# Last output block of the second down projection: packed high/low weights, wide matmuls and a two-part residual

A Trainium2 kernel in raw Bass, reviewed for correctness before it was run.

## The reference

~~~python
import math
import jax, jax.numpy as jnp
from jax import lax
import numpy as np
D_MODEL = 1024
BATCH = 1
SEQ = 512
DEPTH = 2
CHUNK = 64
N_MIXERS = 4
Q_BLOCK = 128
EPS = 1e-6
NEG_INF = -1e30
CONV_WIDTH = 3
MLA_HEADS = 16
MLA_Q_LORA = 256
MLA_KV_LORA = 256
MLA_NOPE = 64
MLA_ROPE = 32
MLA_V = 64
ROPE_THETA = 10000.0
GMLP_BLOCK = 128
GMLP_HALF = 2 * D_MODEL
GMLP_GROUPS = 8
GMLP_GC = GMLP_HALF // GMLP_GROUPS
SWA_WINDOW = 128
WIN_CHUNKS = SWA_WINDOW // CHUNK
WIN_KEYS = WIN_CHUNKS * CHUNK
SWA_Q_HEADS = 16
SWA_KV_HEADS = 4
SWA_GROUP = SWA_Q_HEADS // SWA_KV_HEADS
SWA_HD = 64
REL_BUCKETS = 32
REL_MAX_DIST = 128
FFN_HIDDEN = ((8 * D_MODEL + 3 * 256 - 1) // (3 * 256)) * 256
kernel_name = "hybrid_chunk_causal_interleaved_trunk"
def n_layers_of(m):
    return len(range(m, DEPTH, N_MIXERS))
def rms_norm(x, g):
    xf = x.astype(jnp.float32)
    y = xf * lax.rsqrt(jnp.mean(xf * xf, axis=-1, keepdims=True) + EPS)
    return (y * g.astype(jnp.float32)).astype(x.dtype)
def layer_norm(x, g, b):
    xf = x.astype(jnp.float32)
    mu = jnp.mean(xf, axis=-1, keepdims=True)
    xc = xf - mu
    y = xc * lax.rsqrt(jnp.mean(xc * xc, axis=-1, keepdims=True) + EPS)
    return (y * g.astype(jnp.float32) + b.astype(jnp.float32)).astype(x.dtype)
def rope_tables(seq, dim):
    inv = ROPE_THETA ** (-jnp.arange(0, dim, 2, dtype=jnp.float32) / dim)
    ang = jnp.arange(seq, dtype=jnp.float32)[:, None] * inv[None, :]
    return jnp.cos(ang), jnp.sin(ang)
def apply_rope(x, cos, sin):
    x1, x2 = jnp.split(x.astype(jnp.float32), 2, axis=-1)
    return jnp.concatenate([x1 * cos - x2 * sin, x2 * cos + x1 * sin], axis=-1).astype(x.dtype)
def t5_bucket(rel):
    half = REL_BUCKETS // 2
    max_exact = half // 2
    ret = jnp.where(rel > 0, half, 0)
    n = jnp.abs(rel)
    nf = jnp.maximum(n, 1).astype(jnp.float32)
    large = max_exact + (jnp.log(nf / max_exact) / math.log(REL_MAX_DIST / max_exact)
                         * (half - max_exact)).astype(jnp.int32)
    large = jnp.minimum(large, half - 1)
    return ret + jnp.where(n < max_exact, n, large)
def short_conv_mixer(h, w_in, conv_w, w_out):
    b_gate, c_gate, xt = jnp.split(h @ w_in, 3, axis=-1)
    z = c_gate * xt
    conv = lax.conv_general_dilated(
        z, conv_w[:, None, :], window_strides=(1,), padding=[(CONV_WIDTH - 1, 0)],
        dimension_numbers=('NWC', 'WIO', 'NWC'), feature_group_count=D_MODEL)
    return (b_gate * conv) @ w_out
def mla_mixer(h, w_dq, q_g, w_uq, w_dkv, kv_g, w_ukv, w_o):
    bsz, s, _ = h.shape
    cq = rms_norm(h @ w_dq, q_g)
    q = (cq @ w_uq).reshape(bsz, s, MLA_HEADS, MLA_NOPE + MLA_ROPE)
    q_nope, q_rope = q[..., :MLA_NOPE], q[..., MLA_NOPE:]
    ckv = h @ w_dkv
    c_kv = rms_norm(ckv[..., :MLA_KV_LORA], kv_g)
    kv = (c_kv @ w_ukv).reshape(bsz, s, MLA_HEADS, MLA_NOPE + MLA_V)
    k_nope, v = kv[..., :MLA_NOPE], kv[..., MLA_NOPE:]
    cos, sin = rope_tables(s, MLA_ROPE)
    q_rope = apply_rope(q_rope, cos[:, None, :], sin[:, None, :])
    k_rope = apply_rope(ckv[..., MLA_KV_LORA:], cos, sin)
    scale = (MLA_NOPE + MLA_ROPE) ** -0.5
    pos = jnp.arange(s)
    outs = []
    for j in range(s // Q_BLOCK):
        q0, q1 = j * Q_BLOCK, (j + 1) * Q_BLOCK
        kend = q1
        logits = (jnp.einsum('bqhd,bkhd->bhqk', q_nope[:, q0:q1], k_nope[:, :kend])
                  + jnp.einsum('bqhr,bkr->bhqk', q_rope[:, q0:q1], k_rope[:, :kend]))
        logits = logits.astype(jnp.float32) * scale
        mask = (pos[None, :kend] // CHUNK) <= (pos[q0:q1, None] // CHUNK)
        logits = jnp.where(mask[None, None], logits, NEG_INF)
        p = jax.nn.softmax(logits, axis=-1).astype(v.dtype)
        outs.append(jnp.einsum('bhqk,bkhd->bqhd', p, v[:, :kend]))
    o = jnp.concatenate(outs, axis=1).reshape(bsz, s, MLA_HEADS * MLA_V)
    return o @ w_o
def gmlp_mixer(h, w_in, ln_g, ln_b, w_s, b_s, w_out):
    bsz, s, _ = h.shape
    uv = jax.nn.gelu(h @ w_in)
    u, v = uv[..., :GMLP_HALF], uv[..., GMLP_HALF:]
    v = layer_norm(v, ln_g, ln_b)
    v = v.reshape(bsz, s // GMLP_BLOCK, GMLP_BLOCK, GMLP_GROUPS, GMLP_GC)
    t = jnp.arange(GMLP_BLOCK)
    mask = (t[None, :] // CHUNK) <= (t[:, None] // CHUNK)
    ws = jnp.where(mask[None], w_s, jnp.zeros_like(w_s))
    z = jnp.einsum('gts,bnsgc->bntgc', ws, v) + b_s.T[None, None, :, :, None]
    return (u * z.reshape(bsz, s, GMLP_HALF)) @ w_out
def window_keys(t):
    nc = t.shape[1]
    tp = jnp.concatenate([jnp.zeros_like(t[:, :WIN_CHUNKS - 1]), t], axis=1)
    return jnp.concatenate([tp[:, w:w + nc] for w in range(WIN_CHUNKS)], axis=2)
def swa_sink_mixer(h, w_qkv, sinks, w_o, rel_bias):
    bsz, s, _ = h.shape
    nc = s // CHUNK
    qkv = h @ w_qkv
    qw, kvw = SWA_Q_HEADS * SWA_HD, SWA_KV_HEADS * SWA_HD
    q = qkv[..., :qw].reshape(bsz, nc, CHUNK, SWA_KV_HEADS, SWA_GROUP, SWA_HD)
    k = qkv[..., qw:qw + kvw].reshape(bsz, nc, CHUNK, SWA_KV_HEADS, SWA_HD)
    v = qkv[..., qw + kvw:].reshape(bsz, nc, CHUNK, SWA_KV_HEADS, SWA_HD)
    kw, vw = window_keys(k), window_keys(v)
    logits = jnp.einsum('bcqhgd,bckhd->bchgqk', q, kw).astype(jnp.float32) * SWA_HD ** -0.5
    qi = jnp.arange(CHUNK)
    kj = jnp.arange(WIN_KEYS)
    rel = kj[None, :] - (WIN_CHUNKS - 1) * CHUNK - qi[:, None]
    bias = rel_bias[t5_bucket(rel)].astype(jnp.float32)
    bias = bias.transpose(2, 0, 1).reshape(SWA_KV_HEADS, SWA_GROUP, CHUNK, WIN_KEYS)
    logits = logits + bias[None, None]
    key_chunk = jnp.arange(nc)[:, None] - (WIN_CHUNKS - 1) + kj[None, :] // CHUNK
    valid = key_chunk >= 0
    logits = jnp.where(valid[None, :, None, None, None, :], logits, NEG_INF)
    sink = jnp.broadcast_to(
        sinks.astype(jnp.float32).reshape(SWA_KV_HEADS, SWA_GROUP)[None, None, :, :, None, None],
        logits.shape[:-1] + (1,))
    p = jax.nn.softmax(jnp.concatenate([logits, sink], axis=-1), axis=-1)[..., :-1]
    o = jnp.einsum('bchgqk,bckhd->bcqhgd', p.astype(vw.dtype), vw)
    return o.reshape(bsz, s, qw) @ w_o
def swiglu_ffn(h, w_gate, w_up, w_down):
    return (jax.nn.silu(h @ w_gate) * (h @ w_up)) @ w_down
def setup_inputs(seed: int = 0) -> dict:
    key = jax.random.key(seed)
    ks = iter(jax.random.split(key, 40))
    f32 = jnp.float32
    def w(shape, fan_in):
        return jax.random.normal(next(ks), shape, f32) * fan_in ** -0.5
    def gain(shape):
        return 1.0 + 0.05 * jax.random.normal(next(ks), shape, f32)
    na, nb, ncm, nd = (n_layers_of(m) for m in range(N_MIXERS))
    d = D_MODEL
    return {
        "x": jax.random.normal(next(ks), (BATCH, SEQ, d), f32),
        "norm_mix_g": gain((DEPTH, d)),
        "norm_ffn_g": gain((DEPTH, d)),
        "ffn_w_gate": w((DEPTH, d, FFN_HIDDEN), d),
        "ffn_w_up": w((DEPTH, d, FFN_HIDDEN), d),
        "ffn_w_down": w((DEPTH, FFN_HIDDEN, d), FFN_HIDDEN),
        "final_norm_g": gain((d,)),
        "rel_bias": 0.5 * jax.random.normal(next(ks), (REL_BUCKETS, SWA_Q_HEADS), f32),
        "conv_w_in": w((na, d, 3 * d), d),
        "conv_w": w((na, CONV_WIDTH, d), CONV_WIDTH),
        "conv_w_out": w((na, d, d), d),
        "mla_w_dq": w((nb, d, MLA_Q_LORA), d),
        "mla_q_norm_g": gain((nb, MLA_Q_LORA)),
        "mla_w_uq": w((nb, MLA_Q_LORA, MLA_HEADS * (MLA_NOPE + MLA_ROPE)), MLA_Q_LORA),
        "mla_w_dkv": w((nb, d, MLA_KV_LORA + MLA_ROPE), d),
        "mla_kv_norm_g": gain((nb, MLA_KV_LORA)),
        "mla_w_ukv": w((nb, MLA_KV_LORA, MLA_HEADS * (MLA_NOPE + MLA_V)), MLA_KV_LORA),
        "mla_w_o": w((nb, MLA_HEADS * MLA_V, d), MLA_HEADS * MLA_V),
        "gmlp_w_in": w((ncm, d, 2 * GMLP_HALF), d),
        "gmlp_ln_g": gain((ncm, GMLP_HALF)),
        "gmlp_ln_b": 0.02 * jax.random.normal(next(ks), (ncm, GMLP_HALF), f32),
        "gmlp_w_s": w((ncm, GMLP_GROUPS, GMLP_BLOCK, GMLP_BLOCK), GMLP_BLOCK),
        "gmlp_b_s": gain((ncm, GMLP_GROUPS, GMLP_BLOCK)),
        "gmlp_w_out": w((ncm, GMLP_HALF, d), GMLP_HALF),
        "swa_w_qkv": w((nd, d, (SWA_Q_HEADS + 2 * SWA_KV_HEADS) * SWA_HD), d),
        "swa_sinks": jax.random.normal(next(ks), (nd, SWA_Q_HEADS), f32),
        "swa_w_o": w((nd, SWA_Q_HEADS * SWA_HD, d), SWA_Q_HEADS * SWA_HD),
    }
def reference(x, norm_mix_g, norm_ffn_g, ffn_w_gate, ffn_w_up, ffn_w_down, final_norm_g,
              rel_bias, conv_w_in, conv_w, conv_w_out, mla_w_dq, mla_q_norm_g, mla_w_uq,
              mla_w_dkv, mla_kv_norm_g, mla_w_ukv, mla_w_o, gmlp_w_in, gmlp_ln_g, gmlp_ln_b,
              gmlp_w_s, gmlp_b_s, gmlp_w_out, swa_w_qkv, swa_sinks, swa_w_o):
    for i in range(DEPTH):
        m, j = i % N_MIXERS, i // N_MIXERS
        h = rms_norm(x, norm_mix_g[i])
        if m == 0:
            y = short_conv_mixer(h, conv_w_in[j], conv_w[j], conv_w_out[j])
        elif m == 1:
            y = mla_mixer(h, mla_w_dq[j], mla_q_norm_g[j], mla_w_uq[j], mla_w_dkv[j],
                          mla_kv_norm_g[j], mla_w_ukv[j], mla_w_o[j])
        elif m == 2:
            y = gmlp_mixer(h, gmlp_w_in[j], gmlp_ln_g[j], gmlp_ln_b[j], gmlp_w_s[j],
                           gmlp_b_s[j], gmlp_w_out[j])
        else:
            y = swa_sink_mixer(h, swa_w_qkv[j], swa_sinks[j], swa_w_o[j], rel_bias)
        x = x + y
        h = rms_norm(x, norm_ffn_g[i])
        x = x + swiglu_ffn(h, ffn_w_gate[i], ffn_w_up[i], ffn_w_down[i])
    return rms_norm(x, final_norm_g)
_drawn_inputs = setup_inputs
def setup_inputs(seed=0):
    import zlib
    import numpy as np
    out = dict(_drawn_inputs(seed))
    spreads = {}
    factors = {'mla_q_norm_g': 8.0, 'mla_kv_norm_g': 8.0}
    for name, (base, spread) in spreads.items():
        noise = np.random.default_rng([zlib.crc32(name.encode()), seed]).standard_normal(out[name].shape)
        drawn = base * np.exp(spread * noise) if base else spread * noise
        out[name] = __import__('jax').numpy.asarray(drawn.astype(out[name].dtype))
    for name, factor in factors.items():
        out[name] = (out[name] * factor).astype(out[name].dtype)
    return out
~~~

## The kernel before

This version passed the check below.

Parts that the change does not touch are left out, as marked.

~~~python
from contextlib import ExitStack
import concourse.bass as bass
from concourse import mybir
F32 = mybir.dt.float32
F32R = mybir.dt.float32r
ACT = mybir.ActivationFunctionType
ALU = mybir.AluOpType
ds = bass.ds
P = 128
EPS = 1e-6
X_BANK, X_BANKS = 3, 4
STAT_BANK = 7
OPS = 7
X_OF = [0, 1, 2, 3, 5, 4, 6]
def make_plan():
    shape = {
        "conv_in": (3, 8, [0, 1, 2], 3, [0, 1, 2]),
        "conv_out": (4, 2, [0, 1, 2, 3], 4, [0, 1, 2, 3]),
        "down0": (8, 4, [0, 1, 2, 3] * 2, 2, [0, 1]),
        "latent": (5, 1, [0, 1, 2, 3, 0], 5, [0, 1, 2, 3, 4]),
        "kv_up": (4, 1, [2, 3, 0, 1], 0, []),
        "q_up": (4, 1, [2, 3, 0, 1], 0, []),
# ... lines 23 to 54 left out
def trunk_kernel(nc, w, consts, out):
    x_dram = w["x"].rearrange("b s d -> (b s) d")
    out_dram = out.rearrange("b s d -> (b s) d")
    S, D = x_dram.shape
    F = w["ffn_w_gate"].shape[2]
    DC = D // P
    FC = F // P
    TB = S // P
    HEADS, NOPE, ROPE, VD = 16, 64, 32, 64
    QK = NOPE + ROPE
    HALF = ROPE // 2
    LORA = w["mla_w_dq"].shape[2]
    LC = LORA // P
    SCALE = float(QK) ** -0.5
    PAIRS = HEADS // 2
    GROUP = 4
    GROUPS = HEADS // GROUP
# ... lines 72 to 75 left out
    DOWN = [(sum(quarter[:q]), quarter[q]) for q in range(4)]
# ... lines 77 to 82 left out
    G_ROWS = at
    L_OFF = [P * j * (j + 1) // 2 for j in range(TB)]
    L_COLS = L_OFF[-1] + TB * P
    PT_OFF = {0: 0, 1: 512, 3: 896, 2: 1024}
    with ExitStack() as ctx:
        cursor = [0]
        ARENA = 207 * 1024
        arena = ctx.enter_context(nc.sbuf_tensor("arena", [P, ARENA // 4], F32))
        base = nc.sbuf_base - ARENA
        def place(name, dims, dt, offset=None):
            size = 4
            for n in dims[1:]:
                size *= n
            size = -(-size // 32) * 32
            if offset is None:
                offset = cursor[0]
                cursor[0] += size
            assert offset + size <= ARENA
            return nc.alloc_sbuf_tensor_at(name, dims, dt, offset=base + offset), offset, offset + size
        xT, _, _ = place("xT", [P, DC, S], F32)
        hid_lo, HL, HL_END = place("hid_lo", [P, FC, S], F32R)
        hid_hi, HID, HID_END = place("hid_hi", [P, FC, S], F32R)
        xg_hi, XG, _ = place("xg_hi", [P, DC, S], F32R)
        xg_lo, _, XG_END = place("xg_lo", [P, DC, S], F32R)
        wgt_hi, WH, _ = place("wgt_hi", [P, 4, 1024], F32R)
        wgt_lo, WL, _ = place("wgt_lo", [P, 4, 1024], F32R)
        raw, RAW, _ = place("raw", [P, 4, 1024], F32)
        inv, INV, _ = place("inv", [P, S], F32)
        sq, SQ, _ = place("sq", [P, S], F32)
        sq_sum, SQ_SUM, _ = place("sq_sum", [P, S], F32)
        ident_t, _, _ = place("ident", [P, P], F32)
        ident = ident_t[:, :]
        mean_r, _, _ = place("mean", [P, P], F32R)
        mean = mean_r[:, :].bitcast(F32)
        sum_hi, _, _ = place("sum_hi", [P, S], F32R, SQ)
        sum_lo, _, _ = place("sum_lo", [P, S], F32R, SQ_SUM)
        gain, _, _ = place("gain", [P, G_ROWS], F32)
        small, _, _ = place("small", [P, 64], F32)
        _, TMP, TMP_END = place("tmp_region", [P, 3848], F32)
        c_r, _, e = place("c_r", [P, S], F32, TMP)
        x_r, _, e = place("x_r", [P, S], F32, e)
        z, _, e = place("z", [P, S + 2], F32, e)
        cv, _, e = place("cv", [P, S], F32, e)
        y, _, e = place("y", [P, S], F32, e)
        N = S // 2
        x_op, _, e = place("x_op", [P, 2, DC // 2, OPS, N], F32R, XG_END - 8 * DC // 2 * OPS * N)
        x_op_hi, x_op_lo = x_op[:, 0], x_op[:, 1]
# ... lines 130 to 155 left out
        LAT = DC
        FREE_HI, FREE_LO = HID + (LAT + 2 * LC) * S * 4, HL + (LAT + 2 * LC) * S * 4
# ... lines 158 to 160 left out
        q_odd, _, _ = place("q_odd", [P, PAIRS, S], F32, HL)
        q_Ts = [q_even, q_odd]
        v_nat, _, e = place("v_nat", [P, TB, HEADS * VD], F32, FREE_HI)
        mask, _, e = place("mask", [P, S], F32, e)
        q_sin, _, e = place("q_sin", [P, S], F32, e)
        assert e <= HID_END
        prob, _, e = place("prob", [P, 2, L_COLS], F32, FREE_LO)
        c_kv, _, e2 = place("c_kv", [P, LC, S], F32, e)
        c_q, _, e2 = place("c_q", [P, LC, S], F32, e2)
        q_cos, _, e2 = place("q_cos", [P, S], F32, e2)
        assert e2 <= HL_END
        k_own, _, e2 = place("k_own", [P, S], F32, FREE_LO)
        k_other, _, e2 = place("k_other", [P, S], F32, e2)
        assert e2 <= e
        q_turned, _, _ = place("q_turned", [P, 2, 2, S], F32, TMP)
        prob_T, _, e = place("prob_T", [P, 1, L_COLS], F32, e)
        prob_T2, _, e3 = place("prob_T2", [P, 1, L_COLS], F32, TMP + (5 * S + 8) * 4)
        prob_Ts = [prob_T, prob_T2]
        assert e <= HL_END and e3 <= TMP_END
        o_nat, _, e = place("o_nat", [P, TB, D], F32, XG)
        LW = 2 * P
        ext_hi, _, e = place("ext_hi", [P, 6, LW], F32R, e)
        ext_lo, _, e = place("ext_lo", [P, 6, LW], F32R, e)
        gain_row, _, e = place("gain_row", [P, LW], F32, e)
        assert e <= XG_END
        o_chunk, _, e = place("o_chunk", [P, 2, S], F32, TMP)
        low, sums, rec = (small[:, 8 * n:8 * n + 8].rearrange("p (b j) -> p b j", b=2) for n in range(3))
        root_c, inv_c = small[:, 32:32 + TB], small[:, 40:40 + TB]
        inv_col, part_c, ss = small[:, 0:TB], small[:, 8:8 + TB], small[:, 16:16 + TB]
        part_sum = small[:, 24:24 + TB]
        ps = ctx.enter_context(nc.psum_tensor("ps", [P, 8, 512], F32))
        def sem(name):
            return ctx.enter_context(nc.semaphore(name))
        ident_in, tables_in, mix_in, gain_in = sem("ident_in"), sem("tables_in"), sem("mix_in"), sem("gain_in")
        x_in = [sem(f"x_in{c}") for c in range(4)]
        raw_in = [sem(f"raw_in{s}") for s in range(4)]
        w_hi, w_lo, w_used = sem("w_hi"), sem("w_lo"), sem("w_used")
        front_hi, front_lo = sem("front_hi"), sem("front_lo")
        mean_set, z_pad, gain_turned, gain_ready = sem("mean_set"), sem("z_pad"), sem("gain_turned"), sem("gain_ready")
        x_turned, x_copied, sq_other, sq_rest = sem("x_turned"), sem("x_copied"), sem("sq_other"), sem("sq_rest")
        tile_free = sem("tile_free")
        x_hi, x_lo = sem("x_hi"), sem("x_lo")
        sq_zero, sq_new, sq_added = sem("sq_zero"), sem("sq_new"), sem("sq_added")
        sum_hi_done, sum_lo_done = sem("sum_hi_done"), sem("sum_lo_done")
        stat_done, root_done, inv_done = sem("stat_done"), sem("root_done"), sem("inv_done")
        conv_step, y_new, y_hi, y_lo = sem("conv_step"), sem("y_new"), sem("y_hi"), sem("y_lo")
        block_done, x_last, ss_done = sem("block_done"), sem("x_last"), sem("ss_done")
        part_summed, inv_spread, inv_picked = sem("part_summed"), sem("inv_spread"), sem("inv_picked")
        gain_row_in, part_done, last_gained = sem("gain_row_in"), sem("part_done"), sem("last_gained")
        h_new, h_hi, h_lo = sem("h_new"), sem("h_hi"), sem("h_lo")
        xg_new, t_new, x_op_split, x_op_done = sem("xg_new"), sem("t_new"), sem("x_op_split"), sem("x_op_done")
        pair_in = [sem("pair_in_gate"), sem("pair_in_up")]
        sum_done, sum_ve, op_hi, op_lo, op_used = sem("sum_done"), sem("sum_ve"), sem("op_hi"), sem("op_lo"), sem("op_used")
        s1_done, s1_read, w_u3_done, c12_done = sem("s1_done"), sem("s1_read"), sem("w_u3_done"), sem("c12_done")
        c11_done, u2_done = sem("c11_done"), sem("u2_done")
        set_read, gate_new, act_done, res_new = sem("set_read"), sem("gate_new"), sem("act_done"), sem("res_new")
        rope_step, k_rope_done = sem("rope_step"), sem("k_rope_done")
        lat_sq, lat_added, ms_done, lat_scaled = sem("lat_sq"), sem("lat_added"), sem("ms_done"), sem("lat_scaled")
        log_done, lat_eps_done = sem("log_done"), sem("lat_eps_done")
        lat_hi, lat_lo = sem("lat_hi"), sem("lat_lo")
        k_prod, k_out, v_prod, v_out = sem("k_prod"), sem("k_out"), sem("v_prod"), sem("v_out")
        k_rope_in, q_tables_in = sem("k_rope_in"), sem("q_tables_in")
        q_prod, q_nope, q_rot = sem("q_prod"), sem("q_nope"), sem("q_rot")
        q_rope_in = [sem(f"q_rope_in{pair}") for pair in range(PAIRS)]
        s_prod, s_read, exp_done = sem("s_prod"), sem("s_read"), sem("exp_done")
        rec_done, p_ready, p_turned = sem("rec_done"), sem("p_ready"), sem("p_turned")
        pt_front, pt_back, pv_done = sem("pt_front"), sem("pt_back"), sem("pv_done")
        o_hi, o_lo = sem("o_hi"), sem("o_lo")
        inv_ready = sem("inv_ready")
        out_scaled, out_turned, out_nat, stored = (sem(n) for n in ("out_scaled", "out_turned", "out_nat", "stored"))
        out_final = [sem("out_final_ve"), sem("out_final_sc")]
        passed = {e.engine: sem(f"passed_{n}") for n, e in (("sp", nc.sync), ("pool", nc.gpsimd), ("dve", nc.vector))}
        def wait(eng, semaphore, value):
            if isinstance(value, int) and value <= 0:
                return
            eng.wait_ge(semaphore, value)
# ... lines 237 to 242 left out
        conv_in, conv_out = chunked(w["conv_w_in"][0]), chunked(w["conv_w_out"][0])
        w_dq, w_uq = chunked(w["mla_w_dq"][0]), chunked(w["mla_w_uq"][0])
        w_dkv, w_ukv, w_o = chunked(w["mla_w_dkv"][0]), chunked(w["mla_w_ukv"][0]), chunked(w["mla_w_o"][0])
        gates = [chunked(w["ffn_w_gate"][l]) for l in range(2)]
        ups = [chunked(w["ffn_w_up"][l]) for l in range(2)]
        downs = [chunked(w["ffn_w_down"][l]) for l in range(2)]
        def down_place(i, u):
            if isinstance(i, int) and i == 0:
                return u // 2, u % 2
            return u % 4, u // 4
        FRONT = 384
        LAST = [(0, 4), (4, 2), (6, 4), (10, 4), (14, 4), (18, 4)]
        def last_home(part, ext, u):
            c0, n = LAST[u]
            if u < 2:
                return ext[:, c0:c0 + n, :].rearrange("p c m -> p (c m)")
            return part[:, u - 2, 0:n * LW]
        def last_chunk(part, ext, c):
            if c < 6:
                return ext[:, c, :]
            return part[:, (c - 6) // 4, (c - 6) % 4 * LW:((c - 6) % 4 + 1) * LW]
        def source(name, i, u):
            if name == "last":
                c0, n = LAST[u]
                return downs[1][:, c0:c0 + n, D - LW:D], n, LW
            if name == "conv_in":
                return conv_in[:, :, ds(i * P + (1, 2, 0)[u] * D, P)], DC, P
            if name in ("conv_out", "mla_out"):
                m = conv_out if name == "conv_out" else w_o
                return m[:, :, ds(i * (4 * P) + u * P, P)], DC, P
            if name.startswith("down"):
                q, t = down_place(i, u)
                c0, n = DOWN[q]
                return downs[int(name[-1])][:, c0:c0 + n, ds(i * (2 * P) + t * P, P)], n, P
            if name == "latent":
                m, c0, n = ((w_dkv, 0, P), (w_dkv, P, P), (w_dkv, LORA + ROPE - QK, QK), (w_dq, 0, P), (w_dq, P, P))[u]
                return m[:, :, c0:c0 + n], DC, n
            if name == "kv_up":
                return w_ukv[:, :, u * 512:(u + 1) * 512], LC, 512
            return w_uq[:, :, u * GROUP * QK:(u + 1) * GROUP * QK], LC, GROUP * QK
        def unit_numbers(name, i, u):
            ub, n, slots, _, _ = shape[name]
            if isinstance(i, int):
# ... lines 286 to 311 left out
        def unit_hi(eng, name, i, u):
# ... lines 313 to 315 left out
            if name == "last":
                if u >= 2:
                    eng.wait_ge(w_used, U0["down1"] + 2 * 8 + 4 + (u - 2) + 1)
                nc.scalar.activation(last_home(wgt_hi, ext_hi, u), raw[:, s, 0:n * LW], ACT.Copy).then_inc(w_hi, 1)
                return
            if prev is not None:
# ... lines 322 to 331 left out
        def unit_lo(eng, name, i, u):
# ... lines 333 to 335 left out
            if name == "last":
                nc.vector.tensor_tensor(last_home(wgt_lo, ext_lo, u), raw[:, s, 0:n * LW],
                                        last_home(wgt_hi, ext_hi, u).bitcast(F32), ALU.subtract).then_inc(w_lo, 1)
                return
            if width == QK:
# ... lines 341 to 347 left out
        def prepare(eng, make, name, i, u):
# ... lines 349 to 354 left out
            make(eng, name, i + ahead // ub, ahead % ub)
        def product(acc, wh, wl, xh, xl, first, last, onto=False):
            nc.tensor.matmul(acc, wh, xh, start=first, stop=False, skip_group_check=onto)
            nc.tensor.matmul(acc, wh, xl, start=False, stop=False, skip_group_check=onto)
# ... lines 359 to 398 left out
        X_POOL = DC - 3
        def squares_before(n):
            return X_POOL + (n - 1) * DC if n else 0
        ROOT = {0: 0, 1: 1, 2: 2, 3: 5, 4: 6}
        SQ_NEW = [X_POOL, X_POOL + 2 * DC - 1]
        def mean_rows(part):
            nc.tensor.matmul(ps[:, STAT_BANK, :], mean[:, :], part, start=True, stop=True).then_inc(stat_done, 1)
        def mean_of_parts(hi, lo):
            nc.tensor.matmul(ps[:, STAT_BANK, :], mean_r[:, :], hi[:, :], start=True, stop=False)
            nc.tensor.matmul(ps[:, STAT_BANK, :], mean_r[:, :], lo[:, :], start=False, stop=True).then_inc(stat_done, 1)
        def statistic(norm):
            pe = nc.tensor
# ... lines 411 to 427 left out
        Q_BANK = [6, 7, 3, 6, 7, 3, 6, 7, 6, 7, 6, 7]
# ... lines 429 to 432 left out
        PAIRS_F = FC // 2
# ... lines 434 to 456 left out
        PART_SIZE, PART_DONE, USED_BEFORE = [1, 3, 1, 2], [1, 4, 5, 7], [1, 4, 6, 7]
        READY = [1, 4, 4, 4, 7, 5, 7]
# ... lines 459 to 542 left out
        def _(pool):
# ... lines 544 to 558 left out
            def add_square(n, m, ready, count):
# ... lines 560 to 564 left out
                pool.wait_ge(sq_zero, n // 2 + 1)
                nc.gpsimd.tensor_tensor(sq_sum[:, :], sq_sum[:, :], sq[:, :], ALU.add).then_inc(sq_added, 1)
            def weight_sums(l, i, par):
                b = blocks(par)
# ... lines 569 to 571 left out
                if not isinstance(free, int) or free >= 0:
                    wait(pool, op_lo, free + 4)
                    wait(pool, sum_done, done)
                nc.gpsimd.tensor_tensor(wide(w_sum, 0), b["A21"], b["A22"], ALU.add).then_inc(sum_done, 1)
                if not isinstance(free, int) or free >= 0:
                    wait(pool, op_lo, free + 4)
# ... lines 578 to 622 left out
        def _(sc):
# ... lines 624 to 641 left out
            def front_unit_hi(u):
                sc.wait_ge(raw_in[u], 16)
                nc.scalar.activation(wgt_hi[:, u, 0:512], raw[:, u, 0:512], ACT.Copy).then_inc(front_hi, 1)
                nc.scalar.activation(wgt_hi[:, u, 512:1024], raw[:, u, 512:1024], ACT.Copy).then_inc(w_hi, 1)
            x_hi_of(0)
            front_unit_hi(0)
# ... lines 648 to 669 left out
            prepare(sc, unit_hi, "conv_in", 0, 2)
            def conv_body(i, first=False):
                if not first:
                    prepare(sc, unit_hi, "conv_in", i, 0)
                    prepare(sc, unit_hi, "conv_in", i, 1)
                wait(sc, y_new, i + 1)
                nc.scalar.activation(chunk(hid_hi, i), y[:, :], ACT.Copy).then_inc(y_hi, 1)
                if not first:
                    prepare(sc, unit_hi, "conv_in", i, 2)
# ... lines 679 to 681 left out
            conv_body(DC - 1)
            def x_op_hi_of(l, c, step, first, last):
                sc.wait_ge(t_new, DC * 2 * l + 4 * c + (1, 3, 4)[step])
                nc.scalar.activation(x_op_hi[:, c, first:last, :], stage[:, first + 1:last + 1, :],
# ... lines 686 to 713 left out
            def ffn(l, n_root):
                def hidden_hi(q):
                    nc.scalar.activation(hid_hi[:, 2 * q:2 * q + 2, :], hid[:, 2 * q:2 * q + 2, :], ACT.Copy).then_inc(h_hi, 2)
                def copy_u2(g, op0, bank):
                    wait(sc, op_used, op0 + 3)
                    wait(sc, w_u3_done, g)
                    nc.scalar.activation(u2, ps[:, bank, 0:N], ACT.Copy).then_inc(u2_done, 1)
                def group(i, par, first=False):
                    g, op0 = group_no(l, i, par), op_no(l, i, par, 0)
                    nxt = after(l, i, par)
# ... lines 724 to 863 left out
            def head_out(pair):
                sc.wait_ge(pv_done, pair + 1)
                nc.scalar.activation(hid_hi[:, pair, :], ps[:, 6 + pair % 2, :], ACT.Copy).then_inc(o_hi, 1)
            exponentials(0, 0)
            exponentials(0, 1)
# ... lines 869 to 889 left out
            ffn(1, 5)
            def down1_body(i, first=False):
                for u in range(8):
                    if i == 2 and u == 7:
# ... lines 894 to 921 left out
        def _(ve):
# ... lines 923 to 931 left out
            for m in range(DC):
# ... lines 933 to 936 left out
                if m in (0, 3):
# ... lines 938 to 942 left out
                    nc.vector.tensor_tensor(wgt_lo[:, u, 512:1024], raw[:, u, 512:1024],
                                            wgt_hi[:, u, 512:1024].bitcast(F32), ALU.subtract).then_inc(w_lo, 1)
                elif m == 6:
                    unit_lo(ve, *plan["home"][2])
            for n, part in enumerate((x_r, y)):
                ve.wait_ge(sq_other, n + 2)
                if n:
                    ve.wait_ge(sq_rest, n)
                nc.vector.tensor_tensor(c_r[:, :], c_r[:, :], part[:, :], ALU.add).then_inc(sq_rest, 1)
            ve.wait_ge(gain_turned, 2)
            nc.vector.tensor_copy(gain[:, 2 * DC:G_ROWS], ps[:, STAT_BANK, 2 * DC:G_ROWS]).then_inc(gain_ready, 1)
            ve.wait_ge(sq_added, X_POOL)
            ve.wait_ge(sq_rest, 2)
            nc.vector.tensor_tensor(c_r[:, :], c_r[:, :], sq_sum[:, :], ALU.add).then_inc(sq_rest, 1)
            prepare(ve, unit_lo, "conv_in", 0, 0)
            ve.wait_ge(sum_hi_done, 1)
# ... lines 959 to 963 left out
            ve.wait_ge(sum_lo_done, 1)
            def conv_body(i, first=False, bank=0):
                unit = i * 3 + U0["conv_in"]
                step = 4 * i
# ... lines 968 to 978 left out
                nc.vector.scalar_tensor_tensor(x_r[:, :], z[:, 1:S + 1], gain[:, ds(i + rows["tap1"], 1)], cv[:, :],
                                               ALU.mult, ALU.add).then_inc(conv_step, 1)
                wait(ve, conv_step, step + 3)
                nc.vector.scalar_tensor_tensor(cv[:, :], z[:, 0:S], gain[:, ds(i + rows["tap0"], 1)], x_r[:, :],
                                               ALU.mult, ALU.add).then_inc(conv_step, 1)
                prepare(ve, unit_lo, "conv_in", i, 1 + int(first))
                wait(ve, w_used, unit + 3)
# ... lines 986 to 999 left out
            def first_sums(l):
# ... lines 1001 to 1004 left out
                ve.wait_ge(sum_done, done)
                nc.vector.tensor_tensor(wide(w_sum, 0), b["A21"], b["A22"], ALU.add).then_inc(sum_done, 1)
                third_sum(l, 0, 1)
                ve.wait_ge(sum_done, done + 1)
# ... lines 1009 to 1018 left out
            def residual(m, bank, used):
                wait(ve, w_used, used)
                nc.vector.tensor_tensor(chunk(xT, m), ps[:, bank, :], chunk(xT, m), ALU.add).then_inc(tile_free, 1)
            def scaled_residual(l, m, bank, used):
                wait(ve, w_used, used)
                nc.vector.tensor_tensor(res[:, :], ps[:, bank, :], inv[:, :], ALU.mult).then_inc(res_new, 1)
                wait(ve, res_new, m + (DC * l + 1))
                nc.vector.tensor_tensor(chunk(xT, m), res[:, :], chunk(xT, m), ALU.add).then_inc(tile_free, 1)
            def x_op_lo_of(l, c, step, first, last):
                ve.wait_ge(x_op_split, 12 * l + 3 * c + step + 1)
                nc.vector.tensor_tensor(x_op_lo[:, c, first:last, :], stage[:, first + 1:last + 1, :],
                                        x_op_hi[:, c, first:last, :].bitcast(F32), ALU.subtract).then_inc(x_op_done, 1)
            def out_body(name, i):
                l = int(name == "mla_out")
                for u in range(4):
# ... lines 1034 to 1041 left out
                    def add_square():
                        if m:
                            n0 = squares_before(2 * l + 1)
                            ve.wait_ge(sq_new, SQ_NEW[l] + m)
                            ve.wait_ge(sq_added, n0 + m)
                            nc.vector.tensor_tensor(sq_sum[:, :], sq_sum[:, :], sq[:, :], ALU.add).then_inc(sq_added, 1)
                    residual(m, u, U0[name] + m + 1)
                    weights(m - 1)
# ... lines 1050 to 1074 left out
            def ffn(l, n_inv):
                def hidden_lo(q):
                    ve.wait_ge(h_hi, FC * l + 2 * q + 2)
                    nc.vector.tensor_tensor(hid_lo[:, 2 * q:2 * q + 2, :], hid[:, 2 * q:2 * q + 2, :],
                                            hid_hi[:, 2 * q:2 * q + 2, :].bitcast(F32), ALU.subtract).then_inc(h_lo, 2)
                quarters = hid[:, :, :].rearrange("p c (h n) -> p (c h) n", h=2)
                def group(i, par, first=False, last=False):
                    g, op0 = group_no(l, i, par), op_no(l, i, par, 0)
                    nxt = None if last and par else after(l, i, par)
# ... lines 1084 to 1105 left out
                    if early:
                        nc.vector.tensor_tensor(to[:, 3, 0:P], ps[:, b0 + 1, 0:P], s1[:, 0:P], ALU.add).then_inc(c11_done, 1)
                        nc.vector.tensor_tensor(to[:, 3, P:N], ps[:, b0 + 1, P:N], s1[:, P:N], ALU.add).then_inc(s1_read, 1)
                        nc.vector.tensor_tensor(u2, ps[:, b0 + 1, N:S], s1[:, :], ALU.add).then_inc(u2_done, 1)
                        weights(1)
                    else:
                        nc.vector.tensor_tensor(to[:, 3, :], ps[:, b0 + 1, 0:N], s1[:, :], ALU.add).then_inc(s1_read, 1)
                        weights(1)
                        wait(ve, s1_read, g + 1)
                        nc.vector.tensor_tensor(to[:, 3, :], ps[:, b0 + 1, N:S], to[:, 3, :], ALU.add).then_inc(c11_done, 1)
                    wait(ve, u2_done, g + 1)
                    nc.vector.tensor_tensor(w_u3[:, :, :], ps[:, b0 + 2, :].rearrange("p (h n) -> p h n", h=2),
                                            u2.unsqueeze(1).broadcast_to([P, 2, N]), ALU.add).then_inc(w_u3_done, 1)
                    if nxt is None:
                        for q in range(3, 6):
# ... lines 1121 to 1127 left out
                    wait(ve, c11_done, g + 1)
                    nc.vector.tensor_tensor(to[:, 2, :], ps[:, b0 + 3, N:S], w_u3[:, 0, :], ALU.add).then_inc(c12_done, 1)
                    nc.vector.tensor_tensor(to[:, 0:2, :], ps[:, b0 + 2:b0 + 4, 0:N],
                                            w_u3[:, 1, :].unsqueeze(1).broadcast_to([P, 2, N]),
                                            ALU.add).then_inc(set_read, 1)
                    weights(3)
                    if then is not None:
# ... lines 1135 to 1158 left out
            def tile_end(u, first):
                return u >= 6 if first else u % 4 == 3
            def down0_body(i, first=False):
                for u in range(8):
                    if tile_end(u, first):
# ... lines 1164 to 1181 left out
            def add_squares(k):
                ve.wait_ge(lat_sq, LC * (k + 1))
                nc.vector.tensor_tensor(lat_square[:, 0, :], lat_square[:, 0, :], lat_square[:, 1, :],
                                        ALU.add).then_inc(lat_added, 1)
            def latent_mean(k):
                ve.wait_ge(stat_done, 4 + k)
                nc.vector.scalar_tensor_tensor(lat_mean[:, :], ps[:, STAT_BANK, :], float(D // LORA), lat_eps[:, :], ALU.mult,
                                               ALU.add).then_inc(ms_done, 1)
            def c_q_out(c):
                ve.wait_ge(lat_sq, LC + c + 1)
# ... lines 1192 to 1203 left out
            ve.wait_ge(stat_done, 3)
            nc.vector.tensor_scalar(lat_eps[:, :], ps[:, STAT_BANK, :], EPS, EPS, ALU.add, ALU.mult).then_inc(lat_eps_done, 1)
            for c in range(LC):
                prepare(ve, unit_lo, "latent", 0, c)
# ... lines 1208 to 1231 left out
            ve.wait_ge(tile_free, B0 + LC + 1)
            nc.vector.tensor_tensor(k_rope[NOPE:P, :], k_rope[NOPE:P, :], rope_s[NOPE:P, :], ALU.add).then_inc(rope_step, 1)
            add_squares(1)
            ve.wait_ge(rope_step, 3)
# ... lines 1236 to 1266 left out
            def row_low(hd, ns=(0, 1, 2, 3)):
# ... lines 1268 to 1270 left out
                for n in ns:
                    j = (3, 1, 2, 0)[n]
                    W = (j + 1) * P
# ... lines 1274 to 1330 left out
            def copy_out(m, bank):
                wait(ve, out_turned, m + 1)
                nc.vector.tensor_copy(o_nat[:, :, ds(m * P, P)],
                                      ps[:, bank, :].rearrange("p (t f) -> p t f", t=TB)).then_inc(out_nat, 1)
            def down1_body(i, first=False):
                for u in range(8):
                    if u == 2 and not first:
# ... lines 1338 to 1351 left out
            down1_body(1)
            down1_body(2)
            prepare(ve, unit_lo, "last", 0, 1)
            spread = res[:, :].rearrange("p (t f) -> p t f", t=TB)
            nc.vector.tensor_tensor(spread, inv[:, :].rearrange("p (t f) -> p t f", t=TB),
                                    ident.unsqueeze(1).broadcast_to([P, TB, P]), ALU.mult).then_inc(inv_spread, 1)
            ve.wait_ge(inv_spread, 1)
            nc.vector.reduce_sum(inv_col, spread, axis=mybir.AxisListType.X).then_inc(inv_picked, 1)
            copy_out(DC - 3, 5)
            copy_out(DC - 2, 4)
            copy_out(DC - 1, 5)
            ve.wait_ge(stat_done, 7)
            nc.vector.reduce_sum(part_sum, ps[:, STAT_BANK, :].rearrange("p (t f) -> p t f", t=TB),
                                 axis=mybir.AxisListType.X).then_inc(part_summed, 1)
            ve.wait_ge(part_summed, 1)
            nc.vector.tensor_scalar(part_c, part_sum, 1.0 / D, EPS, ALU.mult, ALU.add).then_inc(part_done, 1)
            for t in range(TB):
                tail = o_nat[:, t, D - LW:D]
                ve.wait_ge(out_nat, DC)
                ve.wait_ge(inv_picked, 1)
                ve.wait_ge(block_done, t + 1)
                nc.vector.scalar_tensor_tensor(tail, ps[:, shape["last"][4][t], 0:LW], inv_col[:, t:t + 1], tail,
                                               ALU.mult, ALU.add).then_inc(x_last, 1)
                ve.wait_ge(x_last, t + 1)
                ve.wait_ge(gain_row_in, 16)
                nc.vector.tensor_tensor(res[:, 0:LW], tail, gain_row[:, :], ALU.mult).then_inc(last_gained, 1)
                ve.wait_ge(root_done, t + 1)
                nc.vector.reciprocal(inv_c[:, t:t + 1], root_c[:, t:t + 1]).then_inc(inv_done, 1)
                ve.wait_ge(inv_done, t + 1)
                ve.wait_ge(last_gained, t + 1)
                nc.vector.tensor_scalar(o_nat[:, t, FRONT:D - LW], o_nat[:, t, FRONT:D - LW], inv_c[:, t:t + 1], None, ALU.mult)
                nc.vector.tensor_scalar(tail, res[:, 0:LW], inv_c[:, t:t + 1], None, ALU.mult).then_inc(out_final[0], 1)
        @block.tensor
        def _(pe):
            def turn_x(m):
                if m % 2 == 0:
                    pe.wait_ge(x_in[m // 2], 16)
                if m >= X_BANKS:
                    pe.wait_ge(x_copied, m - X_BANKS + 1)
                for t in range(TB):
                    ins = nc.tensor.transpose(ps[:, X_BANK + m % X_BANKS, t * P:(t + 1) * P],
                                              x_nat[:, t, m * P:(m + 1) * P], ident)
                ins.then_inc(x_turned, 1)
            def turn_gains(n):
                nc.tensor.transpose(ps[:, STAT_BANK, 0:n], gain_rows[0:n, :], ident[0:n, 0:n]).then_inc(gain_turned, 1)
            def keep_warm(n):
                for _ in range(n):
# ... lines 1399 to 1422 left out
            def down_unit(name, i, u):
# ... lines 1424 to 1430 left out
                for k in range(n):
                    c = c0 + k
                    if isinstance(i, int) and i == 0 and t == 0:
                        pe.wait_ge(h_lo, l * FC + c + 1)
                    col = slice(k * P, k * P + P)
                    ins = product(ps[:, t, :], wgt_hi[:, s, col], wgt_lo[:, s, col], hid_hi[:, c, :],
# ... lines 1437 to 1494 left out
            wide_phase("conv_out", y_lo, 0)
            def seven_product(l, i, par, p, ks, first=False):
                bank, half = ((0, 0), (2, 0), (1, 1) if first else (0, 0), (2, 1), (1, 0), (3, 1), (3, 0))[p]
                g = group_no(l, i, par)
# ... lines 1499 to 1599 left out
            def logits(hd):
# ... lines 1601 to 1603 left out
                for n, js in enumerate(((3,), (1,), (2, 0))):
                    if hd:
                        pe.wait_ge(s_read, 3 * (hd - 1) + n + 1)
                    for j in js:
                        W = (j + 1) * P
# ... lines 1609 to 1725 left out
            seven_phase(1, 3)
            def turn_out(m, buf):
                wait(pe, out_scaled, m + 1)
                wait(pe, out_nat, m)
# ... lines 1730 to 1732 left out
            for u in range(8):
                down_unit("down1", 0, u)
            turn_out(0, 0)
            for i in range(1, 3):
                down_tile("down1", i, 0, turn=lambda: turn_out(2 * i - 1, 1))
                down_tile("down1", i, 1, turn=lambda: turn_out(2 * i, 0))
            def turn_rest():
                pe.wait_ge(out_nat, DC - 2)
                for buf in range(2):
                    for t in range(TB):
                        ins = nc.tensor.transpose(ps[:, 4 + buf, t * P:(t + 1) * P],
                                                  xT[:, DC - 2 + buf, t * P:(t + 1) * P], ident)
                    ins.then_inc(out_turned, 1)
                pe.wait_ge(inv_ready, 6)
                pe.wait_ge(sq_added, squares_before(5) - 2)
                for t in range(TB):
                    ins = nc.tensor.transpose(ps[:, STAT_BANK, t * P:(t + 1) * P], sq_sum[:, t * P:(t + 1) * P], ident)
                ins.then_inc(stat_done, 1)
            for t in range(TB):
                tok = slice(t * P, (t + 1) * P)
                tile_wait(pe, "last", 0, t)
                for c in range(FC):
                    if t == 0 and c in [c0 for c0, _ in LAST]:
                        pe.wait_ge(w_lo, U0["last"] + [c0 for c0, _ in LAST].index(c) + 1)
                    ins = product(ps[:, shape["last"][4][t], 0:LW], hid_hi[:, c, tok], hid_lo[:, c, tok],
                                  last_chunk(wgt_hi, ext_hi, c), last_chunk(wgt_lo, ext_lo, c), c == 0, c == FC - 1)
                    if t == 0 and c == FC // 2:
                        turn_out(DC - 3, 1)
                    if t == 1 and c == FC // 2:
                        turn_rest()
                ins.then_inc(block_done, 1)
_INS = ["x", "norm_mix_g", "norm_ffn_g", "ffn_w_gate", "ffn_w_up", "ffn_w_down", "final_norm_g", "conv_w_in",
        "conv_w", "conv_w_out", "mla_w_dq", "mla_q_norm_g", "mla_w_uq", "mla_w_dkv", "mla_kv_norm_g",
        "mla_w_ukv", "mla_w_o"]
def shape_constants(seq, rope_dim, theta=10000.0):
    import numpy as np
    ident = np.eye(P, dtype=np.float32)
    mask = np.zeros((P, seq), np.float32)
    mask[0:P // 2, seq - P // 2:seq] = -1e30
    inv = (np.float32(theta) ** (-np.arange(0, rope_dim, 2, dtype=np.float32) / np.float32(rope_dim))).astype(np.float32)
    ang = inv[:, None] * np.arange(seq, dtype=np.float32)[None, :]
    cos, sin = np.cos(ang), np.sin(ang)
    q_cos = np.concatenate([cos] * 8)
    q_sin = np.concatenate([sin] * 8)
    k_own, k_other = np.zeros((P, seq), np.float32), np.zeros((P, seq), np.float32)
    k_own[:] = np.concatenate([cos, cos, cos, -cos] * 2)
    k_other[:] = np.concatenate([sin, sin, -sin, sin] * 2)
    return np.concatenate([ident, mask, q_cos, q_sin, k_own, k_other], axis=1).astype(np.float32)
def kernel(**inputs):
    import numpy as np
    import concourse.bacc as bacc
# ... lines 1784 to 1786 left out
    for name in _INS:
        a = np.ascontiguousarray(inputs[name])
        arrays[f"in_{name}"] = a
        args[name] = nc.dram_tensor(f"in_{name}", a.shape, mybir.dt.from_np(a.dtype), kind="ExternalInput").ap()
# ... lines 1791 to 1793 left out
    consts = nc.dram_tensor("constants", table.shape, F32, kind="ExternalInput").ap()
    out = nc.dram_tensor("out", shape, F32, kind="ExternalOutput").ap()
# ... lines 1796 to 1799 left out
~~~

## The change

The last 256 output columns are computed with tokens on the PSUM partitions, as three float32r partial products per hidden chunk. Placing the high and low weight parts in one tensor lets a single 512-column matmul multiply `hid_hi` by both parts, one wide instruction instead of two narrow ones. The `hid_lo` times high-weight product then accumulates onto the first half of the bank, and the vector engine adds both halves into the residual. The last token block keeps the narrow form, so that the tail of the kernel has only one vector add after its final matmul.

~~~diff
--- before.py
+++ after.py
@@ -103,10 +103,10 @@
         hid_lo, HL, HL_END = place("hid_lo", [P, FC, S], F32R)
         hid_hi, HID, HID_END = place("hid_hi", [P, FC, S], F32R)
         xg_hi, XG, _ = place("xg_hi", [P, DC, S], F32R)
         xg_lo, _, XG_END = place("xg_lo", [P, DC, S], F32R)
-        wgt_hi, WH, _ = place("wgt_hi", [P, 4, 1024], F32R)
-        wgt_lo, WL, _ = place("wgt_lo", [P, 4, 1024], F32R)
+        wgt, WH, e = place("wgt", [P, 2, 4, 1024], F32R)
+        wgt_hi, wgt_lo, WL = wgt[:, 0], wgt[:, 1], (WH + e) // 2
         raw, RAW, _ = place("raw", [P, 4, 1024], F32)
         inv, INV, _ = place("inv", [P, S], F32)
         sq, SQ, _ = place("sq", [P, S], F32)
         sq_sum, SQ_SUM, _ = place("sq_sum", [P, S], F32)
@@ -178,10 +178,10 @@
         prob_Ts = [prob_T, prob_T2]
         assert e <= HL_END and e3 <= TMP_END
         o_nat, _, e = place("o_nat", [P, TB, D], F32, XG)
         LW = 2 * P
-        ext_hi, _, e = place("ext_hi", [P, 6, LW], F32R, e)
-        ext_lo, _, e = place("ext_lo", [P, 6, LW], F32R, e)
+        ext, _, e = place("ext", [P, 2, 6, LW], F32R, e)
+        ext_hi, ext_lo = ext[:, 0], ext[:, 1]
         gain_row, _, e = place("gain_row", [P, LW], F32, e)
         assert e <= XG_END
         o_chunk, _, e = place("o_chunk", [P, 2, S], F32, TMP)
         low, sums, rec = (small[:, 8 * n:8 * n + 8].rearrange("p (b j) -> p b j", b=2) for n in range(3))
@@ -211,8 +211,9 @@
         xg_new, t_new, x_op_split, x_op_done = sem("xg_new"), sem("t_new"), sem("x_op_split"), sem("x_op_done")
         pair_in = [sem("pair_in_gate"), sem("pair_in_up")]
         sum_done, sum_ve, op_hi, op_lo, op_used = sem("sum_done"), sem("sum_ve"), sem("op_hi"), sem("op_lo"), sem("op_used")
         s1_done, s1_read, w_u3_done, c12_done = sem("s1_done"), sem("s1_read"), sem("w_u3_done"), sem("c12_done")
+        tail_half = sem("tail_half")
         c11_done, u2_done = sem("c11_done"), sem("u2_done")
         set_read, gate_new, act_done, res_new = sem("set_read"), sem("gate_new"), sem("act_done"), sem("res_new")
         rope_step, k_rope_done = sem("rope_step"), sem("k_rope_done")
         lat_sq, lat_added, ms_done, lat_scaled = sem("lat_sq"), sem("lat_added"), sem("ms_done"), sem("lat_scaled")
@@ -260,8 +261,12 @@
         def last_chunk(part, ext, c):
             if c < 6:
                 return ext[:, c, :]
             return part[:, (c - 6) // 4, (c - 6) % 4 * LW:((c - 6) % 4 + 1) * LW]
+        def last_both(c):
+            if c < 6:
+                return ext[:, :, c, :]
+            return wgt[:, :, (c - 6) // 4, (c - 6) % 4 * LW:((c - 6) % 4 + 1) * LW]
         def source(name, i, u):
             if name == "last":
                 c0, n = LAST[u]
                 return downs[1][:, c0:c0 + n, D - LW:D], n, LW
@@ -1369,8 +1374,12 @@
                 tail = o_nat[:, t, D - LW:D]
                 ve.wait_ge(out_nat, DC)
                 ve.wait_ge(inv_picked, 1)
                 ve.wait_ge(block_done, t + 1)
+                if t < TB - 1:
+                    nc.vector.scalar_tensor_tensor(tail, ps[:, shape["last"][4][t], LW:2 * LW], inv_col[:, t:t + 1], tail,
+                                                   ALU.mult, ALU.add).then_inc(tail_half, 1)
+                    ve.wait_ge(tail_half, t + 1)
                 nc.vector.scalar_tensor_tensor(tail, ps[:, shape["last"][4][t], 0:LW], inv_col[:, t:t + 1], tail,
                                                ALU.mult, ALU.add).then_inc(x_last, 1)
                 ve.wait_ge(x_last, t + 1)
                 ve.wait_ge(gain_row_in, 16)
@@ -1750,17 +1759,23 @@
                 ins.then_inc(stat_done, 1)
             for t in range(TB):
                 tok = slice(t * P, (t + 1) * P)
                 tile_wait(pe, "last", 0, t)
-                for c in range(FC):
+                both = ps[:, shape["last"][4][t], :].rearrange("p (h m) -> p h m", h=2)
+                for c in range(FC) if t < TB - 1 else ():
                     if t == 0 and c in [c0 for c0, _ in LAST]:
                         pe.wait_ge(w_lo, U0["last"] + [c0 for c0, _ in LAST].index(c) + 1)
+                    nc.tensor.matmul(both, hid_hi[:, c, tok], last_both(c), start=c == 0, stop=False)
+                    if t == 0 and c == 3 * FC // 4:
+                        turn_out(DC - 3, 1)
+                    if t == 1 and c == 3 * FC // 4:
+                        turn_rest()
+                for c in range(FC) if t < TB - 1 else ():
+                    ins = nc.tensor.matmul(both[:, 0, :], hid_lo[:, c, tok], last_chunk(wgt_hi, ext_hi, c), start=False,
+                                           stop=c == FC - 1)
+                for c in range(FC) if t == TB - 1 else ():
                     ins = product(ps[:, shape["last"][4][t], 0:LW], hid_hi[:, c, tok], hid_lo[:, c, tok],
                                   last_chunk(wgt_hi, ext_hi, c), last_chunk(wgt_lo, ext_lo, c), c == 0, c == FC - 1)
-                    if t == 0 and c == FC // 2:
-                        turn_out(DC - 3, 1)
-                    if t == 1 and c == FC // 2:
-                        turn_rest()
                 ins.then_inc(block_done, 1)
 _INS = ["x", "norm_mix_g", "norm_ffn_g", "ffn_w_gate", "ffn_w_up", "ffn_w_down", "final_norm_g", "conv_w_in",
         "conv_w", "conv_w_out", "mla_w_dq", "mla_q_norm_g", "mla_w_uq", "mla_w_dkv", "mla_kv_norm_g",
         "mla_w_ukv", "mla_w_o"]
~~~

## The check

The check is the build for the chip, then a run in the instruction-level simulator with its race detector on. The run must end, and the outputs must be finite and agree with the reference within bounds. The ways it can end:

A. it passes
B. a data race: two accesses to the same memory (SBUF, PSUM or DRAM) that nothing orders, a PSUM bank conflict among them
C. a semaphore race: a wait that different increments can meet, or an increment or clear that is not ordered with a wait and can change what the wait sees
D. deadlock or hang: instructions wait on each other for ever, whether the build finds the cycle, the simulator stops, or the run times out
E. NaN or inf turns up in an output or on the way
F. wrong values: finite, but they differ from the reference by more than the check allows
G. a read of memory that was never written or still holds another tile's data, or an access out of bounds
H. the build refuses the kernel: no space, an operand or instruction that the hardware rules do not allow, or a check of the builder such as low-precision accumulation
I. the chip stops the program with an error

## The review, before the run

**Placement.** `wgt` is `[P, 2, 4, 1024]` in 4-byte elements, 32768 bytes per partition. `WL = (WH + e) // 2` gives `WH + 16384`, the old start of `wgt_lo`. `ext` takes 2 * 6 * 256 * 4 = 12288 bytes, with the low part 6144 bytes in, also as before. No address moves, so overlays built on `WH`, `WL` or `XG` keep their overlap and their ordering. `wgt_hi` and `ext_hi` become access patterns, indexed like the existing `x_op_hi = x_op[:, 0]`. The temporary `e` is assigned again before its next use.

**Indices.** FC = 2816 / 128 = 22. For `c < 6`, `last_both` gives `ext[:, :, c, :]`. For 6..21 the slot `(c - 6) // 4` runs 0..3. Both forms are `[P, 2, 256]`, matching `both`. The output is 512 fp32 columns, exactly one bank. Both tensors are F32R, so the operand dtype is unchanged.

**Arithmetic.** Half 0 collects hi·hi and then lo·hi; half 1 collects hi·lo. Their sum is the same three terms that `product` accumulates.

**Written bits.** `start=c == 0` covers all 512 columns, so every column is overwritten first and its bit set. The second loop uses `start=False` on half 0 only, where the bits are set, so it accumulates. The Trainium skill's page "PSUM — Partial Sum Buffer" says a start clears the whole bank over the written quadrants; no other start touches this bank within the tile. The transposes go to banks 4, 5 and 7. For t = 0 and 1 the old code already ran them inside the open group.

**Bank reuse.** `tile_wait(pe, "last", 0, t)` is unchanged. It now guards 512 columns rather than 256. The `down1` tiles are read as whole banks before `tile_free`. The bank list is not shown, so this rests on that pattern.

**Moved transposes.** `turn_out(DC - 3, 1)` moves from c = 11 to c = 3 * 22 // 4 = 16, so it now follows the `w_lo` wait at c = 14. A cycle would need the fifth weight unit to sit behind `copy_out(DC - 3, 5)` on the vector engine. The last `unit_lo` request there, `prepare(ve, unit_lo, "last", 0, 1)`, comes before that copy, and none follows it. The c = 18 wait closes the same way. `turn_rest` at t = 1 needs `out_nat` 6, which that copy supplies. The vector engine's wait for `stat_done` 7 is met by `turn_rest`, before it waits on `block_done`.

**Counts.** `block_done` rises once per t, on the final in-order matmul: the second loop for t < 3, `product` for t = 3. `tail_half` rises three times and is waited at 1, 2, 3 by its only producer. `x_last` still rises once per t, after both halves are added, so its consumers see the full sum.

**Vector RAW.** The first add writes `tail`; `ve.wait_ge(tail_half, t + 1)` precedes the second add, which reads it. Each add has one PSUM input. Block 3 reads only columns 0:256, which is all it wrote.

**Weight lifetime.** The first loop at t = 0 waits for `w_lo` of every unit before its first use. The second loop rereads only those high parts, and nothing later overwrites them. The wide read touches two separate 1 KiB runs, not the slots between them, so writes to later slots do not overlap it.

**Least trusted place.** The accumulation group opens on 512 columns but sees `stop=c == FC - 1` only on the first 256. `skip_group_check` exists in `product`, so some group check is active. If that check tracked columns rather than the bank, the vector read of `LW:2 * LW` would find an open group. The hardware page makes the stop flag inert and the zero region the whole bank, so a bank-level check closes with the final matmul. A second, smaller doubt is the three-dimensional F32R moving operand, which has no visible precedent here but matches the output shape and stays within 512 columns.

Chances: A 83%, B 4%, C 1%, D 3%, E 1%, F 2%, G 2%, H 3%, I 1%.

Forecast: A.

## The result

The version passed the check.

## An earlier try

An earlier version of this change read memory that it had not written, or went out of bounds:

~~~text
RuntimeError: Attempt to read data for sbuf tensor wgt_112 (id: 70) accessed memory that's potentially conflicting with
  - wgt_hi_54 (line 101, 
~~~

From that version to this one:

~~~diff
--- before.py
+++ after.py
@@ -98,20 +98,20 @@
                 offset = cursor[0]
                 cursor[0] += size
             assert offset + size <= ARENA
             return nc.alloc_sbuf_tensor_at(name, dims, dt, offset=base + offset), offset, offset + size
         xT, _, _ = place("xT", [P, DC, S], F32)
         hid_lo, HL, HL_END = place("hid_lo", [P, FC, S], F32R)
         hid_hi, HID, HID_END = place("hid_hi", [P, FC, S], F32R)
         xg_hi, XG, _ = place("xg_hi", [P, DC, S], F32R)
         xg_lo, _, XG_END = place("xg_lo", [P, DC, S], F32R)
-        wgt_hi, WH, _ = place("wgt_hi", [P, 4, 1024], F32R)
-        wgt_lo, WL, _ = place("wgt_lo", [P, 4, 1024], F32R)
+        wgt, WH, e = place("wgt", [P, 2, 4, 1024], F32R)
+        wgt_hi, wgt_lo, WL = wgt[:, 0], wgt[:, 1], (WH + e) // 2
         raw, RAW, _ = place("raw", [P, 4, 1024], F32)
         inv, INV, _ = place("inv", [P, S], F32)
         sq, SQ, _ = place("sq", [P, S], F32)
         sq_sum, SQ_SUM, _ = place("sq_sum", [P, S], F32)
         ident_t, _, _ = place("ident", [P, P], F32)
         ident = ident_t[:, :]
         mean_r, _, _ = place("mean", [P, P], F32R)
         mean = mean_r[:, :].bitcast(F32)
         sum_hi, _, _ = place("sum_hi", [P, S], F32R, SQ)
@@ -175,20 +175,18 @@
         q_turned, _, _ = place("q_turned", [P, 2, 2, S], F32, TMP)
         prob_T, _, e = place("prob_T", [P, 1, L_COLS], F32, e)
         prob_T2, _, e3 = place("prob_T2", [P, 1, L_COLS], F32, TMP + (5 * S + 8) * 4)
         prob_Ts = [prob_T, prob_T2]
         assert e <= HL_END and e3 <= TMP_END
         o_nat, _, e = place("o_nat", [P, TB, D], F32, XG)
         LW = 2 * P
         ext, _, e = place("ext", [P, 2, 6, LW], F32R, e)
         ext_hi, ext_lo = ext[:, 0], ext[:, 1]
-        wgt, _, wgt_end = place("wgt", [P, 2, 4, 1024], F32R, WH)
-        assert wgt_end == RAW and 2 * WL == WH + RAW
         gain_row, _, e = place("gain_row", [P, LW], F32, e)
         assert e <= XG_END
         o_chunk, _, e = place("o_chunk", [P, 2, S], F32, TMP)
         low, sums, rec = (small[:, 8 * n:8 * n + 8].rearrange("p (b j) -> p b j", b=2) for n in range(3))
         root_c, inv_c = small[:, 32:32 + TB], small[:, 40:40 + TB]
         inv_col, part_c, ss = small[:, 0:TB], small[:, 8:8 + TB], small[:, 16:16 + TB]
         part_sum = small[:, 24:24 + TB]
         ps = ctx.enter_context(nc.psum_tensor("ps", [P, 8, 512], F32))
         def sem(name):
~~~

## Which parts matter

Each of these was run through the same check:

- the change without its part at lines 1373 to 1373 (from `nc.vector.scalar_tensor_tensor(tail, ps[:, shape["last"][4][t], 0:LW],`) of the kernel before: passed the check
- the change without its part at lines 1754 to 1762 (from `for c in range(FC):`) of the kernel before: gave wrong values ("output 0 (1, 512, 1024): relative error 6.603e-02 (under 2e-2 is asked for); farthest at (0, 224, 791): -1.6186965703964233 for -0.7336355447769165")

## Why

**One tensor for both parts.** The earlier try kept `wgt_hi` and `wgt_lo` as their own tensors and laid a third, `wgt`, over the same bytes at `WH`. The writes went through the old names and the wide matmul read through the new one. The simulator refused that: "Attempt to read data for sbuf tensor wgt_112 (id: 70) accessed memory that's potentially conflicting with" `wgt_hi_54`. The printed message is cut off after a line number.

The passing version allocates only `wgt` and makes the parts views of it: `wgt_hi, wgt_lo, WL = wgt[:, 0], wgt[:, 1], (WH + e) // 2`. Writer and reader now share one tensor. The overlay's addresses were right, since its assertion `wgt_end == RAW and 2 * WL == WH + RAW` did not fire, so ownership decided.

**Second half of the bank.** For t = 0, 1 and 2 the vector engine reads `LW:2 * LW`, so those 256 columns must be rewritten in each tile. The first wide matmul does this with `start=c == 0` over all 512 columns.

The run with the old tensor loop restored shows what happens otherwise. The vector engine still added the second half, which the narrow products leave alone, and the error was 6.603e-02. The farthest value is at token 224, in block t = 1, and column 791, inside the last 256 columns. Leftover bank content fits this, though the run does not print what was there. The guard `if t < TB - 1` is needed for the same reason: block 3 writes only `0:LW`. Dropping the guard was not run.

**First half of the bank.** The low-token products use `start=False`, so they add to the finished high sum. A `start` on the first of them would clear the bits of the bank, and that matmul would overwrite the high sum in half 0. Half 1 would keep its data. Not run. The Trainium skill's page "PSUM — Partial Sum Buffer" states that a start clears bits, not data, over the whole bank on the written quadrants.

**Two adds into `tail`.** The second add reads what the first wrote, and `ve.wait_ge(tail_half, t + 1)` stands between them. The semaphore rises once per trip for t = 0, 1, 2 and is waited for at 1, 2, 3. `x_last` rises with the last add of each trip, so its waiters see the full sum. Removing the wait was not run.

**Bank handover.** `block_done` is carried by the last matmul of each tile, which comes after every wide one. One increment therefore covers both halves.

**Moved transposes.** FC is 22, so `turn_out(DC - 3, 1)` now runs at c = 16 of t = 0, after the `w_lo` wait at c = 14. In the vector code shown, `prepare(ve, unit_lo, "last", 0, 1)` precedes `copy_out(DC - 3, 5)`, so no weight request shown there waits behind that copy. At t = 1, `turn_rest` needs `out_nat` 6, which that copy supplies. The run ended.

**What is not settled.** The run with the half-1 add removed also passed. The product of `hid_hi` with the low weight part is thus too small, in three of four blocks, for the 2e-2 bound to see. The pass shows that half 1 does no harm when added. It does not show that the low-weight products there are right. A wrong low chunk in `last_both` could pass as well, if its products are as small. Not run. The bank list `shape["last"][4]` is left out, so bank reuse rests on the passing run.

## On a chip

The Trainium skill's pages on PSUM and TensorE support the start and stop pattern and the 512-column moving operand on trn2, so the accumulation itself has a measured basis. The simulator pass leaves open the accuracy of float32r products on the chip and whether the wide form is faster; nothing shown measures either.

## The review in hindsight

The forecast was right. The deciding steps were "`start=c == 0` covers all 512 columns" together with "Block 3 reads only columns 0:256, which is all it wrote". The run with the narrow products restored confirms that a second half which is added without being written in its tile gives wrong values.

The stated main doubt, a group opened on 512 columns and stopped on 256, and the smaller one about a three-dimensional F32R moving operand, were both closed by the pass.

Two points were thinner. Under placement, the review checked addresses and noted that `wgt_hi` and `ext_hi` "become access patterns", but did not say why that matters. The earlier try had the same addresses and was refused because the read went through a different tensor from the write. Address equality alone would not have told the two versions apart.

Under arithmetic, "Their sum is the same three terms" is correct algebra. It did not ask whether the check could see the loss of the term in half 1, and the run without that add shows it cannot. The code hinted at this, since `wgt_lo` is only the remainder left after `wgt_hi` is subtracted.

## What to carry to other kernels

When two buffers are merged so that one instruction can read both, make the old names views of the new tensor; a read through a second tensor laid over bytes that had been written through the old names was refused by the simulator even at matching addresses. When a reader is widened to more of a PSUM bank, check that every trip that reads the extra columns also rewrites them (here with a start that covers them), and that a trip kept in the old form skips the extra read. For a small correction term, drop it in a separate run first: if the check still passes, a pass with the term in place does not show that the term is right.
